# A change to a kernel

A Trainium2 kernel in raw Bass. Each change is traced through the code before it is run; then its result is given, and at the end why.

## The inputs

From the reference program:

~~~python
D_MODEL = 1024
BATCH = 1
SEQ = 256
DEPTH = 2
HEAD_DIM = 64
N_HEADS_A = 8
N_HEADS_B = 8
N_KV_B = 2
GQA_GROUP = N_HEADS_B // N_KV_B
DILATED_BRANCHES = ((128, 1), (512, 4), (2048, 16))
SWA_WINDOW = 128
BLK = 128
ROPE_THETA = 10000.0
D_FF = 3584
N_EXPERTS = 8
TOP_K = 2
RMS_EPS = 1e-5
WIDTH_A = N_HEADS_A * HEAD_DIM
WIDTH_B = N_HEADS_B * HEAD_DIM
KV_WIDTH_B = N_KV_B * HEAD_DIM
MIX_WIDTH = WIDTH_A + WIDTH_B
IN_SIZES = (WIDTH_A, WIDTH_A, WIDTH_A, WIDTH_B, KV_WIDTH_B, KV_WIDTH_B)
IN_WIDTH = sum(IN_SIZES)
IN_SPLITS = tuple(int(c) for c in np.cumsum(IN_SIZES)[:-1])
N_DENSE = (DEPTH + 1) // 2
N_MOE = DEPTH // 2
DEPTH_2 = 1
CTX_LEN = 256
GRID_W = 64
N_HEADS = 8
D_ATTN = N_HEADS * 2 * HEAD_DIM
D_HYENA = D_MODEL
SHORT_CONV = 3
FILTER_EMB = 33
FILTER_ORDER = 64
DECAY_TARGET = 1e-2
FAST_DECAY_PCT = 0.3
SLOW_DECAY_PCT = 1.5
D_FF_2 = 2816
Q_BLOCK = 128
N_MOD = 9
N_PROJ = 3 * D_HYENA + 3 * D_ATTN + 2 * D_MODEL
EPS = 1e-6
_drawn_inputs = setup_inputs
def setup_inputs(seed=0):
    out = dict(first_inputs(seed))
    for name, value in second_inputs(seed + 1).items():
        if name != "x":
            out[name + "_2"] = value
    return out
def setup_inputs(seed=0):
    import zlib
    import numpy as np
    out = dict(_drawn_inputs(seed))
    spreads = {}
    factors = {'mix_norm_a': 3.757,
     'mix_norm_b': 3.913,
     'sinks': 4.783,
     'ffn_norm': 3.191,
     'final_norm': 2.795,
     'b_ada_2': 3.733,
     'norm_g_2': 4.8,
     'hy_conv_b_2': 36.881,
     'filt_b1_2': 4.479,
     'filt_b2_2': 4.377,
     'filt_b3_2': 3.135,
     'filt_freq_2': 8.0,
     'lambda_k1_2': 24.632,
     'subln_g_2': 64.0,
     'lambda_q2_2': 3.835,
     'lambda_k2_2': 6.613}
    for name, (base, spread) in spreads.items():
        noise = np.random.default_rng([zlib.crc32(name.encode()), seed]).standard_normal(out[name].shape)
        drawn = base * np.exp(spread * noise) if base else spread * noise
        out[name] = jnp.asarray(drawn.astype(out[name].dtype))
    for name, factor in factors.items():
        out[name] = (out[name] * factor).astype(out[name].dtype)
    return out
~~~

## The kernel

This version passes the check below. Parts that the changes do not touch are left out, as marked.

~~~python
import math
from contextlib import ExitStack
import numpy as np
import concourse.bass as bass
from concourse import mybir
F32 = mybir.dt.float32
F32R = mybir.dt.float32r
I32 = mybir.dt.int32
U32 = mybir.dt.uint32
ALU = mybir.AluOpType
ACT = mybir.ActivationFunctionType
X = mybir.AxisListType.X
P = 128
SEQ = 256
D = 1024
KC = D // P
TILES = SEQ // P
HD = 64
THETA = 10000.0
FF = 3584
FF2 = 2816
NE = 8
QKV = 2304
BW = 512
FB = 256
NB1 = FF // FB
NB2 = FF2 // FB
NADA = 9 * D // BW
SCALE = HD ** -0.5
LAM_INIT = 0.8 - 0.6 * math.exp(-0.3 * 0)
NEG = -1.0e30
MAGIC = 1.5 * 2.0 ** 23
C1, C2 = 6.28125, float(np.float32(2 * math.pi - 6.28125))
# ... lines 34 to 39 stand in the diff
    parts["ident"] = np.eye(P)
    parts["ones"] = np.ones((P, P))
    i = np.arange(L)[:, None]
    j = np.arange(L)[None, :]
# ... lines 44 to 52 left out
    parts["inv"] = np.broadcast_to(inv, (P, HD // 2))
    sel = np.zeros((P, 2 * P))
    sel[0::32, :P] = 1
    sel[1::32, P:] = 1
# ... lines 57 to 62 stand in the diff
    inv2 = np.float32(THETA) ** (-np.arange(0, half, 2, dtype=np.float32) / np.float32(half))
    t = np.arange(L)
    ang = np.stack([(t // 64).astype(np.float32)[:, None] * inv2, (t % 64).astype(np.float32)[:, None] * inv2], 1)
# ... lines 66 to 71 left out
    tt = t[:, None]
# ... lines 73 to 109 left out
def build(nc, t, out, AT1, N1, AT2, N2):
    ctx = ExitStack()
    with ctx:
        def sb(name, shape, dt=F32):
            return ctx.enter_context(nc.sbuf_tensor(name, shape, dt))
        def sem(name):
            return ctx.enter_context(nc.semaphore(name))
        x = sb("x", [P, TILES, D])
        cs = sb("cs", [P, TILES, D])
        with nc.sbuf_tensor("hTR", [P, KC, SEQ], F32R) as hTR:
            pass
        hT = sb("hT", [P, KC, SEQ])
        with nc.sbuf_tensor("hcTR", [P, KC, SEQ], F32R) as hcTR:
            pass
        hcT = sb("hcT", [P, KC, SEQ])
        with nc.sbuf_tensor("xnR", [P, TILES, D], F32R) as xnR:
            pass
        xn = sb("xn", [P, TILES, D])
        with nc.sbuf_tensor("ringL", [P, 2, KC, BW], F32R) as ringL:
            pass
        ringA = sb("ringA", [P, 2, KC, BW])
        with nc.sbuf_tensor("ringH", [P, 2, KC // 2, BW], F32R) as ringH:
# ... lines 132 to 153 left out
        small = sb("small", [P, 512])
        idx8 = sb("idx8", [P, TILES, 8], U32)
        gates = sb("gates", [P, NE, TILES])
        slots = sb("slots", [P, NE, TILES])
# ... lines 158 to 163 stand in the diff
        with nc.sbuf_tensor("arenaR", [P, AR_N], F32R) as arenaR:
            pass
        with nc.sbuf_tensor("xs", [P, 2, KC, SEQ], F32R) as xs:
# ... lines 167 to 170 left out
        As = sb("As", [P, 2, 2, KC // 2, BW], F32R)
# ... lines 172 to 174 left out
        def ar(off, *shape):
            n = int(np.prod(shape))
            assert off + n <= AR_N, (off, n)
            v = arena[:, off:off + n]
            if len(shape) == 1:
                return v
            if len(shape) == 2:
                return v.rearrange("p (a b) -> p a b", a=shape[0])
            return v.rearrange("p (a b c) -> p a b c", a=shape[0], b=shape[1])
        vec_row = arow[:, :, :].rearrange("p w n -> p (w n)")
        qkT = ar(0, 14, SEQ)
        S = [ar(3584, 4, 384), ar(5120, 4, 384)]
# ... lines 187 to 197 left out
        by_rows = lambda v: v.rearrange("p k n -> p (k n)").rearrange("p (q n) -> p q n", q=FB // P)
        def down_home(p, b):
# ... lines 200 to 209 stand in the diff
        sgW, hhW = (hT[:, k:k + 4, :].rearrange("p k n -> p (k n)").rearrange("p (t n) -> p t n", t=TILES) for k in (0, 4))
        KF = ar(0, 5, D)
        c2 = ar(5120, N2)
# ... lines 213 to 233 left out
        split_c = [xnR[:, :, :].rearrange("p t n -> p (t n)").rearrange("p (k n) -> p k n", k=KC), hcTR]
# ... lines 235 to 248 left out
        ps = ctx.enter_context(nc.psum_tensor("ps", [P, 8, 512], F32))
        def k1(name):
            o, n = AT1[name]
            return c1[:, o:o + n]
# ... lines 253 to 255 left out
        ident = k1("ident")
        ones = k1("ones")
        ident_in, consts_in, vecs_in, ctx_in, rows_in, pos_in = (sem(n) for n in ("ident_in", "consts_in", "vecs_in", "ctx_in", "rows_in", "pos_in"))
# ... lines 259 to 268 left out
        x_ready, x_tile, eps_ready = sem("x_ready"), sem("x_tile"), sem("eps_ready")
        pn_std, pn_xn, pn_tp, pn_hi, pn_lo = (sem(n) for n in ("pn_std", "pn_xn", "pn_tp", "pn_hi", "pn_lo"))
        nrm_std, nrm_xn, nt_tp, nt_act, nt_dve = (sem(n) for n in ("nrm_std", "nrm_xn", "nt_tp", "nt_act", "nt_dve"))
        pj_act, pj_dve = sem("pj_act"), sem("pj_dve")
        silu_done, h_ready, tp_done, hdT_ready, down_done, acc_free = (sem(n) for n in ("silu_done", "h_ready", "tp_done", "hdT_ready", "down_done", "acc_free"))
# ... lines 274 to 276 left out
        xs_high, xs_split, xr_high, xr_split, xg_high, xg_split = (sem(n) for n in ("xs_high", "xs_split", "xr_high", "xr_split", "xg_high", "xg_split"))
        gcol_ready = sem("gcol_ready")
        rope_ready, qt_tp, qt_act, qt_dve = (sem(n) for n in ("rope_ready", "qt_tp", "qt_act", "qt_dve"))
# ... lines 280 to 288 stand in the diff
        lam_ready, sl_sq, sl_std = sem("lam_ready"), sem("sl_sq"), sem("sl_std")
# ... lines 290 to 296 stand in the diff
        out_done = sem("out_done")
        a, b, s, f, ja, jd, q, xc = 0, 0, 0, 0, 0, 0, 0, 0
        ph = {}
        A_LANDED, TILES_THROUGH, landed, through = [], [], [[0, 0], [0, 0]], 0
# ... lines 301 to 359 left out
        XR = {n: i + 1 for i, n in enumerate(["out0", "dense", "out1", "moe", "final", "ff0c", "ff0x"])}
        SQ = {n: i + 1 for i, n in enumerate(["ff0c", "final", "ff0c_out", "mixc", "ff0x_out", "mixx"])}
        PN, at = {}, dict(std=0, xn=0, tp=0, hi=0, lo=0)
# ... lines 363 to 384 left out
        def pairs(eng, nb, first=0, straight=False):
            lo, hi = first // 2, nb // 2
# ... lines 387 to 398 left out
        def blocks(eng, nb, body, head=1):
# ... lines 400 to 412 left out
        def ffn_count(p, T, e, i, u, tt, back=0):
            return e * (2 * p["nb"]) + i * 4 + (2 * u + (tt + 1) * (2 // T) - 2 * back + p["s"])
        def thru(p, T, e, i, u, tt, back=0):
# ... lines 416 to 428 left out
            def done(self, ins):
                ins.then_inc(self.sm, 1)
                self.n += 1
                self.eng.wait_ge(self.sm, self.n)
# ... lines 433 to 459 left out
                def A(n, i, u):
                    a0 = p["a"] + u
                    for h in range(2):
                        if isinstance(i, int) and i == 0 and a0 - 2 not in SPLIT:
                            half_free(a0, h)
                        else:
                            sp.wait_ge(A_split, e * (2 * nb) + i * 4 + (2 * (p["q"] + u) - 3 + h))
                        sl = slice(4 * h, 4 * h + 4)
                        sp.dma_start(ringA[:, a0 % 2, sl, 0:FB], w2d(wg)[:, sl, bass.ds(n * FB, FB)]).then_inc(A_full[a0 % 2][h], 16)
                        sp.dma_start(ringA[:, a0 % 2, sl, FB:BW], w2d(wu)[:, sl, bass.ds(n * FB, FB)]).then_inc(A_full[a0 % 2][h], 16)
# ... lines 470 to 500 left out
                def A(e, i, u):
                    a0 = p["a"] + u
                    for h in range(2):
                        if isinstance(e, int) and e == 0 and isinstance(i, int) and i == 0:
                            half_free(a0, h)
                        else:
                            sp.wait_ge(A_split, e * (2 * nb) + i * 4 + (2 * (p["q"] + u) - 3 + h))
                        sl = slice(4 * h, 4 * h + 4)
                        sp.dma_start(ringA[:, a0 % 2, sl, :], w2d((wg, wu)[u](e))[:, sl, bass.ds(i * BW, BW)]).then_inc(A_full[a0 % 2][h], 16)
# ... lines 510 to 616 left out
        def _(pe):
            mm = nc.tensor.matmul
            tr = nc.tensor.transpose
            def idle_products(n):
                for _ in range(n):
                    mm(ps[:, 0, :], ident, c1[:, 0:BW], start=True, stop=True)
# ... lines 623 to 637 left out
            def turn_rows(nm, tt, hf):
                p = PN[nm]
                pe.wait_ge(pn_xn, p["xn"] + (2 * hf + tt if p["mixed"] else tt) + 1)
                for j in range(4):
                    last = tr(ps[:, rows_bank(nm, tt, hf), j * P:(j + 1) * P], tokens(nm)[:, tt, (4 * hf + j) * P:(4 * hf + j + 1) * P], ident)
                last.then_inc(pn_tp, 1)
# ... lines 644 to 787 left out
            moe = ph["moe"]
            def gate_or_up(e, i, u, h, T, lhs, ready, rows_split_):
                for tt in range(T):
                    bank = u if T == 1 else 2 * u + tt
# ... lines 792 to 826 left out
            def down_part(e, i, u, T, weights=None, qs=range(2)):
                first = isinstance(i, int) and i == 0 and u == 0
# ... lines 829 to 850 left out
            def gather_first():
                pe.wait_ge(sel_ready, 1)
                for half in range(2):
                    for k in range(4):
                        for tt in range(TILES):
                            o = (4 * half + k) * P
                            last = mm(ps[:, 6 + half, k * P:(k + 1) * P], xn[:, tt, o:o + P], sel[:, tt, :], start=tt == 0, stop=tt == TILES - 1)
# ... lines 858 to 895 stand in the diff
                    if not u and not lead:
                        turn_pair(e, i - 1)
                    gate_or_up(e, i, u, 1, 1, lambda l, tt, k: xgs[:, l, k, :], 2 * e + 1, xg_split)
# ... lines 899 to 905 stand in the diff
                        down_part(e, i, 1, 1, last_home)
# ... lines 907 to 911 left out
            def spread_row(n, bank=1):
# ... lines 913 to 921 left out
                else:
                    for q, (g, who) in enumerate(GATE_OF[m]):
                        pe.wait_ge(spread_copied, units_before(n) + q)
                        mm(ps[:, bank, :], k1("pick")[:, who * P:(who + 1) * P], arow[:, n % 2, :], start=True, stop=True).then_inc(spread, 1)
# ... lines 926 to 939 left out
            def heads(l):
                def head(h):
# ... lines 942 to 945 left out
                def turn_heads(c):
                    pe.wait_ge(rope_ready, 3 * l + (1 if c < 8 else 2 if c < 12 else 3))
                    before = c // 2 - 1 if c < 8 else 3 if c < 10 else c // 2
# ... lines 949 to 1068 left out
            before, c0 = k1("before"), 2 * NE
# ... lines 1070 to 1074 left out
            last.then_inc(slot_mm, 1)
            spread_row(16, 5)
            spread_row(17, 4)
            pe.wait_ge(most_ready, 2)
            with pe.If(pe.value_load(most[0:1, 0:1], min_val=0, max_val=SEQ) < CAP + 1):
                gather_first()
                expert(0)
# ... lines 1082 to 1105 stand in the diff
                a0 = p["a"] + q // 2
                if q >= 2:
# ... lines 1108 to 1115 left out
            def filter_layer(j):
# ... lines 1117 to 1120 left out
                mm(ps[0:64, 2, 0:SEQ], flt[0:kk, 64 * j:64 * j + 64], rhs, start=True, stop=True).then_inc(f_mm, 1)
# ... lines 1122 to 1266 left out
            def gates_part(n):
                p, tile, half = ph["gt2"], n // 2, n % 2
                tt, bank = tile % 2, 1 + 2 * (tile % 2)
# ... lines 1270 to 1342 left out
        def _(pool):
            G = nc.gpsimd
            ch = Chain(pool, pool_step)
            ch.done(G.memset(blank, 0.0))
# ... lines 1347 to 1352 stand in the diff
                last = G.tensor_tensor(modT[:, j, :, :], modT[:, j, :, :], vcol[:, 2, 8 * m:8 * m + 8].unsqueeze(2).broadcast_to([P, KC, 2]), ALU.add)
            ch.done(last)
            for j in range(3):
                for who in range(2):
                    ch.done(G.tensor_scalar(adaS[:, j, who, :], modT[:, 2 * j + 1, :, who], 1.0, None, ALU.add))
# ... lines 1358 to 1368 stand in the diff
                pool.dma_start(vec_row, t["b_ada_2"][bias * D:(bias + 1) * D].partition_broadcast(P)).then_inc(gain_in, 16)
                pool.wait_ge(gain_in, 32 * w + 16)
# ... lines 1371 to 1378 left out
                pool.sem_inc(mods_ready, 1)
        @block.scalar
        def _(act):
# ... lines 1382 to 1462 left out
            def feed(p, T, e=0, ahead=False, head=1, leads=True, drains=True, before=None, within=None, split_rows=None, early=False):
# ... lines 1464 to 1556 left out
            def down_high(e, i, u, dst=None, back=1):
# ... lines 1558 to 1563 left out
                A(Bs[:, :, 0, :] if dst is None else dst, ringB[:, b0 % 2, :, :], ACT.Copy).then_inc(B_high, 1)
# ... lines 1565 to 1577 left out
            def context_high(h):
                act.wait_ge(nt_act, 4 * (call["ff0c"] + 1))
                act.wait_ge(nt_dve, 4 * (call["ff0c"] + 1))
                A(split_c[0][:, 4 * h:4 * h + 4, :], hcT[:, 4 * h:4 * h + 4, :], ACT.Copy).then_inc(xs_high, 1)
            def rows_part(e, h):
# ... lines 1583 to 1591 stand in the diff
                    if n == 0 and final:
                        act.wait_ge(gathered, 2 * NE)
                    if n in (0, 1) and final:
# ... lines 1595 to 1597 left out
                def body(i, u, last):
# ... lines 1599 to 1604 left out
                    if last and final:
# ... lines 1606 to 1608 left out
                        act.wait_ge(tile_done, e * (2 * NB1) + nxt[0] * 4 + TILES_THROUGH[ph["moe"]["a"] - 1])
# ... lines 1610 to 1639 left out
            def mod_cols(j, who):
                return lambda k: adaS[:, j, who, k:k + 1], lambda k: modT[:, 2 * j, k, who:who + 1]
# ... lines 1642 to 1770 left out
            act.wait_ge(most_ready, 2)
# ... lines 1772 to 1778 left out
            with act.Else():
                act.wait_ge(pn_lo, PN["ffn1"]["lo"] + 2)
# ... lines 1781 to 1787 left out
            def acc_squares(nm, *turned):
                act.wait_ge(*turned)
# ... lines 1790 to 1812 stand in the diff
                    nc.scalar.preload_act_table(ACT.Silu)
            def context_end(n):
                if n == 1:
# ... lines 1816 to 1822 stand in the diff
            stats(call["mixx"], [(x_ready, XR["ff0x"])], lambda tt: x[:, tt, :], eps=1e-6)
            def context_out(q):
                n, tt = q // 2, q % 2
                act.wait_ge(tile_done, ph["kvc"]["td"] + q + 1)
                A((Vc if n < 2 else Kc)[:, tt, (n % 2) * BW:(n % 2 + 1) * BW], ps[:, tt, :], ACT.Copy).then_inc(pj_act, 1)
# ... lines 1828 to 1830 left out
            def filter_decay(tt):
                if tt:
                    act.wait_ge(f_h, tt)
                A(decay, k2("absdelta"), ACT.Exp, scale=k2("negt")[:, tt:tt + 1]).then_inc(f_dec, 1)
# ... lines 1835 to 1899 left out
            def weigh(n):
# ... lines 1901 to 1903 left out
                for m in range(2):
                    last = A(E2[:, n % 2, m, :], ps[:, 4 + 2 * (n % 2) + m, :], ACT.Exp, bias=small[:, 400 + 2 * (n % 2) + m:401 + 2 * (n % 2) + m],
                             scale=SCALE, accum_out=small[:, 404 + 2 * (n % 2) + m:405 + 2 * (n % 2) + m])
# ... lines 1907 to 1998 left out
        def _(dve):
# ... lines 2000 to 2079 left out
            def feed(p, T, e=0, ahead=False, head=1, leads=True, drains=True, after=None, within=None, split_rows=None, settles=True, early=False):
                nb = p["nb"]
                def hidden(i, u):
                    for tt in range(T):
                        buf = tt if T == 2 else u
                        dve.wait_ge(hd_high, ffn_count(p, T, e, i, u, tt))
                        flat = lambda v: v.rearrange("p a b -> p (a b)")
                        V.tensor_tensor(flat(hds[:, buf, 1, :, :]), ps[:, 2 + tt, 0:FB], f32(flat(hds[:, buf, 0, :, :])), ALU.subtract).then_inc(hdT_ready, 2 // T)
                def body(i, u, last):
                    if not (leads and isinstance(i, int) and i == 0 and u == 0):
                        hidden(*((i, 0) if u else (i - 1, 1)))
                    if within and isinstance(i, int):
                        within(2 * i + u)
                    nxt = (i + 1, 0) if u else (i, 1)
                    if early and isinstance(i, int) and i == 0 and u == 0:
                        dve.wait_ge(A_high, 2 * (p["q"] + 1) + 1)
                        V.tensor_tensor(Bs[:, :, 1, :], by_rows(ringA[:, (p["a"] + 1) % 2, 0:4, :]), f32(Bs[:, :, 0, :]), ALU.subtract).then_inc(A_split, 1)
                    elif not last or ahead:
                        A_parts(p, e, *nxt, 0)
                    if last and split_rows:
                        split_rows(0)
                    if last and drains:
                        dve.wait_ge(B_high, e * nb + i * 2 + (p["b"] + u + 1))
                        hi, lo = down_home(p, p["b"] + u)
                        V.tensor_tensor(lo, ringB[:, (p["b"] + u) % 2, :, :], f32(hi), ALU.subtract).then_inc(B_low, 1)
                    for tt in range(T):
                        buf = tt if T == 2 else u
                        dve.wait_ge(silu_done, ffn_count(p, T, e, i, u, tt))
                        v = ffn_count(p, T, e, i, u, tt, 3 - T)
                        if started(v):
                            dve.wait_ge(tp_done, v)
                        V.tensor_tensor(hh[:, buf, :], sg[:, buf, :], ps[:, buf, FB:BW], ALU.mult).then_inc(h_ready, 2 // T)
                    if not last or ahead:
                        A_parts(p, e, *nxt, 1)
                    if last and split_rows:
                        split_rows(1)
                    if last and drains:
                        hidden(i, u)
                    else:
                        dve.wait_ge(B_high, e * nb + i * 2 + (p["b"] + u + 1))
                        V.tensor_tensor(Bs[:, :, 1, :], ringB[:, (p["b"] + u) % 2, :, :], f32(Bs[:, :, 0, :]), ALU.subtract).then_inc(B_low, 1)
                    if after and isinstance(i, int):
                        after(2 * i + u)
                blocks(dve, nb, body, head)
                if drains and settles:
                    dve.wait_ge(down_done, e * (2 * nb) + (p["s"] + 2 * nb))
            def unit_low(e, i, u, h):
                A_parts(ph["moe"], e, i, u, h)
            def part_low(e, i, u, T, bank=2):
                flat = lambda v: v.rearrange("p a b -> p (a b)")
                for tt in range(T):
                    buf = u if T == 1 else tt
                    dve.wait_ge(hd_high, ffn_count(ph["moe"], T, e, i, u, tt))
                    V.tensor_tensor(flat(hds[:, buf, 1, :, :]), ps[:, bank if T == 1 else tt, 0:FB], f32(flat(hds[:, buf, 0, :, :])), ALU.subtract).then_inc(hdT_ready, 2 // T)
            def pair_low(e, i):
                dve.wait_ge(hd_high, ffn_count(ph["moe"], 1, e, i, 1, 0))
                V.tensor_tensor(hds[:, :, 1, :, :], ps[:, 2, :].rearrange("p (u q c) -> p u q c", u=2, q=2), f32(hds[:, :, 0, :, :]), ALU.subtract).then_inc(hdT_ready, 4)
            def gate_times_up(e, i, T):
                p = ph["moe"]
                for tt in range(T):
# ... lines 2140 to 2144 left out
                    flat = lambda w: w[:, :, :].rearrange("p u n -> p (u n)")
                    V.tensor_tensor(flat(hh) if T == 1 else hhW[:, tt, :], flat(sg) if T == 1 else sgW[:, tt, :], ps[:, 1 if T == 1 else 2 + tt, :], ALU.mult).then_inc(h_ready, 4 // T)
            def down_low(e, i, u, dst=None):
                p = ph["moe"]
                dve.wait_ge(B_high, e * NB1 + i * 2 + (p["b"] + u + 1))
                hi, lo = (Bs[:, :, 0, :], Bs[:, :, 1, :]) if dst is None else dst
# ... lines 2151 to 2168 stand in the diff
                    last = V.scalar_tensor_tensor(at[:, tt, :], k1("iota")[:, 0:NE], float(P), slots[:, :, tt], ALU.mult, ALU.add)
                last.then_inc(placed, 1)
                dve.wait_ge(placed, 1)
                for j in range(2 * TILES):
                    last = V.scalar_tensor_tensor(hit[:, j, :], k1("iota")[:, 0:NE], ixf[:, j % 2, j // 2:j // 2 + 1], at[:, j % 2, :], ALU.is_equal, ALU.mult)
                last.then_inc(placed, 1)
                dve.wait_ge(placed, 2)
# ... lines 2176 to 2191 stand in the diff
            def expert(e):
                first, final = isinstance(e, int) and e == 0, isinstance(e, int) and e == NE - 1
# ... lines 2194 to 2220 stand in the diff
                        part_low(e, i, 0, 1)
# ... lines 2222 to 2228 stand in the diff
                    if last and not final:
                        rows_part(e + 1, 0)
# ... lines 2231 to 2241 left out
                blocks(dve, NB1, body, 3)
                if final:
                    dve.wait_ge(down_done, e * (2 * NB1) + (ph["moe"]["s"] + 2 * NB1))
# ... lines 2245 to 2257 stand in the diff
                ch.done(V.reciprocal(rr[:, 0:2], std[:, 0:2]))
                for tt in range(TILES):
                    last = V.scalar_tensor_tensor(xn[:, tt, :], src(tt), rr[:, tt:tt + 1], gateG[:, g, :], ALU.mult, ALU.mult)
                if signal:
                    last.then_inc(acc_free, 1)
                    dve.wait_ge(acc_free, signal)
                else:
                    ch.done(last)
                V.tensor_tensor(stream[:, :, :], stream[:, :, :], xn[:, :, :], ALU.add).then_inc(x_ready, 1)
# ... lines 2267 to 2288 left out
            def mod_cols(j, who):
                return dict(scale=lambda k: adaS[:, j, who, k:k + 1], bias=lambda k: modT[:, 2 * j, k, who:who + 1])
# ... lines 2291 to 2305 left out
            for l in range(2):
# ... lines 2307 to 2358 left out
                kind = lambda g: "dil" if g < 2 else "win"
# ... lines 2360 to 2470 left out
                V.tensor_scalar(small[:, 320:328], k1("iota")[:, 0:NE], ixf[:, tt, 0:1], small[:, 310 + tt:311 + tt], ALU.is_equal, ALU.mult)
                ch.done(V.tensor_scalar(small[:, 328:336], k1("iota")[:, 0:NE], ixf[:, tt, 1:2], small[:, 312 + tt:313 + tt], ALU.is_equal, ALU.mult))
                ch.done(V.tensor_tensor(gates[:, :, tt], small[:, 320:328], small[:, 328:336], ALU.add))
                ch.done(V.tensor_scalar(chosen[:, tt, :], k1("iota")[:, 0:NE], ixf[:, tt, 0:1], None, ALU.is_equal))
                ch.done(V.scalar_tensor_tensor(chosen[:, tt, :], k1("iota")[:, 0:NE], ixf[:, tt, 1:2], chosen[:, tt, :], ALU.is_equal, ALU.add))
            dve.sem_inc(rt_ready, 1)
            dve.wait_ge(slot_mm, 1)
# ... lines 2478 to 2481 left out
            V.tensor_reduce(small[:, 344:345], ps[:, 0, c0 + 2 * NE:c0 + 3 * NE], X, ALU.max).then_inc(most_ready, 1)
            dve.wait_ge(most_ready, 1)
            V.tensor_copy(most[:, :], small[:, 344:345]).then_inc(most_ready, 1)
            dve.wait_ge(most_ready, 2)
# ... lines 2486 to 2492 stand in the diff
                    rows_part(0, h)
                unit_low(0, 0, 0, 1)
                expert(0)
# ... lines 2496 to 2504 stand in the diff
                    def body(i, u, last):
                        nxt = (i + 1, 0) if u else (i, 1)
# ... lines 2507 to 2517 left out
                    dve.wait_ge(down_done, e * (2 * NB1) + (p["s"] + 2 * NB1))
                    dve.wait_ge(acc_free, e + 1)
                    V.tensor_copy(gcol, gates[:, bass.ds(e, 1), :].rearrange("p o t -> p (o t)")).then_inc(gcol_ready, 1)
# ... lines 2521 to 2523 left out
                    last.then_inc(acc_free, 1)
# ... lines 2525 to 2529 left out
                all_tokens(NE - 1)
# ... lines 2531 to 2556 stand in the diff
            def context_end(n):
                if n == 0:
                    post("ff0c_out", acc, 1, cs, ph["ff0c"]["f"] + 1)
# ... lines 2560 to 2566 stand in the diff
            dve.wait_ge(x_ready, XR["ff0x"])
            norm(call["mixx"], "mixx", x, dst=hT, **mod_cols(1, 0))
            wait((c2_in, 16), (filt_in, 16 * 7))
            fa, fk, fr = flt[0:64, 512:768], flt[0:64, 768:1024], decay[0:64, 0:256]
            for j in range(3):
# ... lines 2572 to 2574 left out
                dve.sem_inc(f_arg, 1)
            nf = k2("notfirst")
            for tt in range(TILES):
# ... lines 2578 to 2581 left out
                if tt:
                    V.tensor_tensor(decay, hs[:, 1, :], hd[:, 1, :], ALU.add).then_inc(f_h, 1)
                    V.tensor_tensor(ha[:, 1, :], hs[:, 1, :], hd[:, 1, :], ALU.subtract).then_inc(f_h, 1)
# ... lines 2585 to 2780 left out
                    last = V.tensor_scalar(hT[:, j, tt * P:(tt + 1) * P], ps[:, 2 * tt, j * P:(j + 1) * P], cols["scale"](j), cols["bias"](j), ALU.mult, ALU.add)
# ... lines 2782 to 2835 left out
~~~

## The check

Each version is built for the chip and then run in the instruction-level simulator with its race detector on. The run must end, and the outputs must be finite and agree with the reference within bounds. A version can fail by a data race, a semaphore race, a deadlock, NaN or inf, wrong values, a read of memory that it has not written, or a refusal by the build. The simulator fills memory that was never written with NaN and refuses most reads of bytes that still belong to an earlier tile.

## Change 1, to the kernel above

~~~diff
--- before.py
+++ after.py
@@ -34,6 +34,8 @@
 C3 = float(2 * math.pi - C1 - C2)
 PI_IN = 3.1415925
 CAP = P
+SKIP = 2 * SEQ
+NROWS = 2 * SKIP + P
 def shape_constants():
     L = SEQ
     parts = {}
@@ -57,6 +59,7 @@
     parts["pick"] = sel
     parts["iota"] = np.broadcast_to(np.arange(P), (P, P))
     parts["before"] = np.triu(np.ones((P, P)), 1)
+    parts["row"] = np.arange(P)[:, None] + P * np.arange(2 * TILES)[None, :]
     first = {k: v for k, v in parts.items()}
     parts = {}
     half = HD // 2
@@ -158,6 +161,10 @@
         most = sb("most", [P, 1], I32)
         place = sb("place", [P, 2 * TILES], U32)
         taken = nc.dram_tensor("taken", ((NE + 1) * P, D), F32, kind="Internal").ap()
+        results = nc.dram_tensor("results", (NROWS, D), F32, kind="Internal").ap()
+        owner = nc.dram_tensor("owner", ((NE + 1) * P, 2), U32, kind="Internal").ap()
+        mine = sb("mine", [P, 2 * TILES, 2], U32)
+        slot_of = sb("slot_of", [P, NE + 1, 2], U32)
         AR_N = 18688
         with nc.sbuf_tensor("arena", [P, AR_N], F32) as arena:
             pass
@@ -200,10 +207,9 @@
             return by_rows(xs[:, 0, :, :] if p["name"] == "ff0x" else hTR[:, :, :]), by_rows(ringH[:, b % 2, :, :])
         last_home = [by_rows(As[:, 1, r, :, :]) for r in range(2)]
         xgT = ar(0, KC, P)
-        ye = arenaR[:, 1024:1024 + D], hTR[:, 0:4, :].rearrange("p k n -> p (k n)")
+        ye = ar(1024, D)
         sel = ar(2048, TILES, P)
-        selg = ar(2304, TILES, P)
-        selT = arenaR[:, 2560:2560 + TILES * P].rearrange("p (t s) -> p t s", t=TILES)
+        returned = ar(4096, 2, TILES * D)
         chosen = ar(2816, TILES, NE)
         xrow = xn[:, 0, :]
         blank = ar(18192, 256)
@@ -280,9 +286,9 @@
         sc_done, nm_ready, e_ready, p_ready = (sem(n) for n in ("sc_done", "nm_ready", "e_ready", "p_ready"))
         pt_done, pt_act, pt_dve, pv_done, o_done = (sem(n) for n in ("pt_done", "pt_act", "pt_dve", "pv_done", "o_done"))
         rt_done, rt_ready, rt_exp = sem("rt_done"), sem("rt_ready"), sem("rt_exp")
-        slot_mm, most_ready, col_ready, sel_ready, selg_ready = (sem(n) for n in ("slot_mm", "most_ready", "col_ready", "sel_ready", "selg_ready"))
+        slot_mm, most_ready, col_ready, sel_ready = (sem(n) for n in ("slot_mm", "most_ready", "col_ready", "sel_ready"))
         cleared, placed, put, rows_back = (sem(n) for n in ("cleared", "placed", "put", "rows_back"))
-        gathered, xg_ready, selg_tp, selgT_ready, mixed_back, added = (sem(n) for n in ("gathered", "xg_ready", "selg_tp", "selgT_ready", "mixed_back", "added"))
+        gathered, xg_ready, named, unnamed, gcol_kept, scattered, results_in = (sem(n) for n in ("gathered", "xg_ready", "named", "unnamed", "gcol_kept", "scattered", "results_in"))
         f_mm, f_arg, f_sin, f_dec, f_h = (sem(n) for n in ("f_mm", "f_arg", "f_sin", "f_dec", "f_h"))
         k_mm, k_copied, rn_mm, rn_read = sem("k_mm"), sem("k_copied"), sem("rn_mm"), sem("rn_read")
         z_used, ut_tp, ut_copied, u_mm, y_ready, i_mm, i_used = (sem(n) for n in ("z_used", "ut_tp", "ut_copied", "u_mm", "y_ready", "i_mm", "i_used"))
@@ -290,7 +296,6 @@
         s2_mm, s2_max, s2_exp, s2_p, s2_tp, s2_pt, s2_pv, s2_o = (sem(n) for n in ("s2_mm", "s2_max", "s2_exp", "s2_p", "s2_tp", "s2_pt", "s2_pv", "s2_o"))
         gates_open = sem("gates_open")
         y_mixed = sem("y_mixed")
-        y_high = sem("y_high")
         xh_high, xh_low, z_first, i_lin, u_high, u_split = (sem(n) for n in ("xh_high", "xh_low", "z_first", "i_lin", "u_high", "u_split"))
         o_scaled, ot_tp, ot_hi, ot_lo = (sem(n) for n in ("o_scaled", "ot_tp", "ot_hi", "ot_lo"))
         wo_std, x_mixed, pn_plain, fin_std, x_out, gated, acc_half, squared = (sem(n) for n in ("wo_std", "x_mixed", "pn_plain", "fin_std", "x_out", "gated", "acc_half", "squared"))
@@ -858,38 +863,17 @@
                     last.then_inc(gathered, 1)
             def turn_taken(e):
                 pe.wait_ge(rows_back, 16 * e)
-                if not isinstance(e, int) or e >= 2:
-                    pe.wait_ge(added, 2 * e - 2)
+                pe.wait_ge(xg_ready, 2 * e)
                 for half in range(2):
                     for k in range(4):
                         o = (4 * half + k) * P
                         last = tr(ps[:, 6 + half, k * P:(k + 1) * P], xrow[:, o:o + P], ident)
                     last.then_inc(gathered, 1)
-            def scatter(e, tt):
-                if tt == 0:
-                    pe.wait_ge(acc_free, e + (moe["f"] + 1))
-                    if not isinstance(e, int) or e < NE - 1:
-                        pe.wait_ge(xg_ready, 2 * e + 4)
-                final = isinstance(e, int) and e == NE - 1
-                if final != bool(tt):
-                    pe.wait_ge(added, 2 * e + tt)
-                bank = 2 if final and tt else 6
-                for half in range(2):
-                    for q in range(2):
-                        last = mm(ps[:, bank + half, :], selT[:, tt, :], ye[q][:, half * 512:(half + 1) * 512], start=q == 0, stop=q == 1)
-                last.then_inc(mixed_back, 1)
             def expert(e):
                 first, final = isinstance(e, int) and e == 0, isinstance(e, int) and e == NE - 1
                 def after(n):
-                    if n in (2, 3) and not first:
-                        scatter(e - 1, n - 2)
-                    if n == NB1 - 2:
-                        pe.wait_ge(selg_ready, e + 1)
-                        for tt in range(TILES):
-                            last = tr(ps[:, 3, tt * P:(tt + 1) * P], selg[:, tt, :], ident)
-                        last.then_inc(selg_tp, 1)
-                        if not final:
-                            turn_taken(e + 1)
+                    if n == NB1 - 2 and not final:
+                        turn_taken(e + 1)
                 def body(i, u, last):
                     lead = first and isinstance(i, int) and i == 0
                     gate_or_up(e, i, u, 0, 1, lambda l, tt, k: xgs[:, l, k, :], 2 * e + 1, xg_split)
@@ -899,7 +883,6 @@
                     if last and final:
                         down_part(e, i - 1, u, 1, qs=(0,))
                         turn_part(e, i, 0, 1)
-                        pe.wait_ge(selgT_ready, e + 1)
                         turn_part(e, i, 1, 1, 3, False)
                         down_part(e, i - 1, u, 1, qs=(1,))
                         down_part(e, i, 0, 1, down_home(moe, moe["b"]))
@@ -1082,24 +1065,19 @@
                 with pe.Fori(1, NE - 1) as e:
                     expert(e)
                 expert(NE - 1)
-                idle_products(2)
-                for tt in range(TILES):
-                    scatter(NE - 1, tt)
             with pe.Else():
                 with pe.Fori(0, NE - 1) as e:
                     all_tokens(e)
                 all_tokens(NE - 1)
             def x_rows(n):
-                if n in (1, 2):
+                if n in (2, 3):
                     for hf in range(2):
-                        turn_rows("ff0x", n - 1, hf)
+                        turn_rows("ff0x", n - 2, hf)
             def x_rows_out(n):
-                if n == 1:
-                    pe.wait_ge(x_ready, XR["moe"])
-                if n in (2, 3):
-                    pe.wait_ge(pn_hi, PN["ff0x"]["hi"] + n - 1)
-                    pe.wait_ge(pn_lo, PN["ff0x"]["lo"] + n - 1)
-            feed(ph["ff0c"], lambda l, tt, k: split_c[l][:, k, tt * P:(tt + 1) * P], 2, ready=2 * ph["ff0c"]["xc"] + 1, xsm=xs_split, head=2, drains=False, after=x_rows, turns_free=x_rows_out)
+                if n in (3, 4):
+                    pe.wait_ge(pn_hi, PN["ff0x"]["hi"] + n - 2)
+                    pe.wait_ge(pn_lo, PN["ff0x"]["lo"] + n - 2)
+            feed(ph["ff0c"], lambda l, tt, k: split_c[l][:, k, tt * P:(tt + 1) * P], 2, ready=2 * ph["ff0c"]["xc"] + 1, xsm=xs_split, head=3, drains=False, after=x_rows, turns_free=x_rows_out)
             feed(ph["ff0x"], lambda l, tt, k: split_x[l][:, k, tt * P:(tt + 1) * P], 2, ready=2 * ph["ff0x"]["xc"] + 1, xsm=xs_split, leads=False)
             def context_tile(q):
                 p, tt = ph["kvc"], q % 2
@@ -1347,6 +1325,12 @@
             pool.wait_ge(o_done, 4)
             for g in range(NE + 1):
                 pool.dma_start(taken[g * P:(g + 1) * P, :].rearrange("p (a b) -> p a b", a=4), blank.unsqueeze(1).broadcast_to([P, 4, 256])).then_inc(cleared, 16)
+            for g in range(2 * TILES):
+                pool.dma_start(results[g * P:(g + 1) * P, :].rearrange("p (a b) -> p a b", a=4), blank.unsqueeze(1).broadcast_to([P, 4, 256])).then_inc(cleared, 16)
+            pool.wait_ge(consts_in, 16)
+            ch.done(G.memset(slot_of[:, :, :].bitcast(F32), 0.0))
+            ch.done(G.tensor_scalar(slot_of[:, :, 0], k1("row")[:, 0:1].broadcast_to([P, NE + 1]), float(2 * SKIP), None, ALU.add))
+            pool.dma_start(owner.rearrange("(e s) c -> s e c", s=P), slot_of[:, :, :]).then_inc(unnamed, 16)
             pool.wait_ge(vt_copied, 1)
             pool.wait_ge(spread_copied, units_before(16))
             for m, j in COL_OF.items():
@@ -1358,11 +1342,23 @@
                     last = G.tensor_tensor(adaS[:, j, who, :], adaS[:, j, who, :], vcol[:, 0, 48 + 16 * j:56 + 16 * j], ALU.mult)
                 ch.done(last)
             pool.sem_inc(mods_ready, 1)
-            pool.wait_ge(cleared, 16 * (NE + 1))
+            pool.wait_ge(cleared, 16 * (NE + 1 + 2 * TILES))
             pool.wait_ge(pn_xn, PN["ffn1"]["xn"] + 2)
-            pool.wait_ge(placed, 4)
+            pool.wait_ge(placed, 6)
             for j in range(2 * TILES):
                 pool.indirect_dma_start(out=taken[:, :], out_offset=bass.IndirectOffsetOnAxis(ap=place[:, j:j + 1], axis=0), in_=xn[:, j % 2, :], in_offset=None).then_inc(put, 16)
+            pool.wait_ge(unnamed, 16)
+            for j in range(2 * TILES):
+                pool.indirect_dma_start(out=owner[:, :], out_offset=bass.IndirectOffsetOnAxis(ap=place[:, j:j + 1], axis=0), in_=mine[:, j, :], in_offset=None).then_inc(named, 16)
+            pool.wait_ge(named, 16 * 2 * TILES)
+            pool.dma_start(slot_of[:, :, :], owner.rearrange("(e s) c -> s e c", s=P)).then_inc(scattered, 16)
+            pool.wait_ge(scattered, 16)
+            for e in range(NE):
+                pool.wait_ge(acc_free, ph["moe"]["f"] + e + 1)
+                pool.indirect_dma_start(out=results[:, :], out_offset=bass.IndirectOffsetOnAxis(ap=slot_of[:, e, 0:1], axis=0), in_=ye, in_offset=None).then_inc(scattered, 16)
+            pool.wait_ge(scattered, 16 * (NE + 1))
+            for choice in range(2):
+                pool.dma_start(returned[:, choice, :].rearrange("p (t n) -> p t n", t=TILES), results[choice * SEQ:(choice + 1) * SEQ, :].rearrange("(t p) n -> p t n", p=P)).then_inc(results_in, 16)
             pool.wait_ge(spread_copied, units_before(NADA))
             pool.wait_ge(pn_lo, PN["ff0x"]["lo"] + 2)
             for w, (gain, bias, rows_, fac) in enumerate(((1, 2, (0, 1), 0.5), (3, 5, (2,), 1.0), (5, 8, (3,), 0.5))):
@@ -1583,9 +1579,11 @@
                 act.wait_ge(xg_ready, 2 * e + (h + 1))
                 A(xgs[:, 0, 4 * h:4 * h + 4, :], xgT[:, 4 * h:4 * h + 4, :], ACT.Copy).then_inc(xg_high, 1)
             def keep_y(e):
+                act.wait_ge(scattered, 16 * e + 16)
+                A(small[:, 354:355], slot_of[:, bass.ds(e, 1), 1].bitcast(F32), ACT.Copy).then_inc(gcol_kept, 1)
+                act.wait_ge(gcol_kept, e + 1)
                 act.wait_ge(down_done, e * (2 * NB1) + (ph["moe"]["s"] + 2 * NB1))
-                act.wait_ge(selgT_ready, e + 1)
-                A(ye[0], ps[:, 4:6, :].rearrange("p a b -> p (a b)"), ACT.Copy, scale=small[:, 354:355]).then_inc(y_high, 1)
+                A(ye, ps[:, 4:6, :].rearrange("p a b -> p (a b)"), ACT.Copy, scale=small[:, 354:355]).then_inc(acc_free, 1)
             def expert(e):
                 first, final = isinstance(e, int) and e == 0, isinstance(e, int) and e == NE - 1
                 def before(n):
@@ -1790,23 +1788,23 @@
                 act.wait_ge(down_done, ph[nm]["s"] + 2 * NB2)
                 squares(lambda tt: ps[:, 4 + 2 * tt:6 + 2 * tt, :].rearrange("p a b -> p (a b)"), 1, 1e-6)
             def x_rows(n):
-                if n == 1:
+                if n == 2:
                     act.wait_ge(x_ready, XR["moe"])
                     squares(lambda tt: x[:, tt, :], 1, 1e-5, lambda tt, q: x_tok[:, tt, :])
-                if n in (2, 3):
-                    tt = n - 2
+                if n in (3, 4):
+                    tt = n - 3
                     scale, shift = mod_cols(0, 0)
                     act.wait_ge(pn_tp, PN["ff0x"]["tp"] + 2 * tt + 1)
                     for j in range(4):
                         last = A(hT[:, j, tt * P:(tt + 1) * P], ps[:, 2, j * P:(j + 1) * P], ACT.Identity, scale=scale(j), bias=shift(j))
                     last.then_inc(pn_hi, 1)
-                if n == 3:
+                if n == 4:
                     act.wait_ge(pn_hi, PN["ff0x"]["hi"] + 2)
                     act.wait_ge(pn_lo, PN["ff0x"]["lo"] + 2)
                     for h in range(2):
                         A(split_x[0][:, 4 * h:4 * h + 4, :], hT[:, 4 * h:4 * h + 4, :], ACT.Copy).then_inc(xs_high, 1)
             def x_stats(n):
-                if n == 1:
+                if n == 2:
                     for tt in range(TILES):
                         tile_stats("ff0x", tt, x, [(x_ready, XR["final"])])
                         tile_root(tt, tt + 1, D, 1e-6)
@@ -1816,7 +1814,7 @@
                     acc_squares("ff0c", pn_tp, PN["ff0x"]["tp"] + 4)
                 if n == 2:
                     stats(call["mixc"], [(x_ready, XR["ff0c"])], lambda tt: cs[:, tt, :], eps=1e-6)
-            feed(ph["ff0c"], 2, ahead=True, head=2, drains=False, before=x_rows, within=x_stats)
+            feed(ph["ff0c"], 2, ahead=True, head=3, drains=False, before=x_rows, within=x_stats)
             feed(ph["ff0x"], 2, head=2, leads=False, before=context_end)
             chunks(call["mixc"], *mod_cols(1, 1), hcT)
             acc_squares("ff0x", nt_tp, 8 * (call["mixc"] + 1))
@@ -2151,18 +2149,13 @@
                 V.tensor_tensor(lo, ringB[:, (p["b"] + u) % 2, :, :], f32(hi), ALU.subtract).then_inc(B_low, 1)
             def acc(tt):
                 return ps[:, 4 + 2 * tt:6 + 2 * tt, :].rearrange("p a b -> p (a b)")
-            def one_hot(e, n, gated):
-                flat = lambda v: v[:, bass.ds(e, 1), :].rearrange("p o t -> p (o t)")
-                pcol, gcol = (small[:, 346:348], small[:, 348:350]) if gated else (small[:, 350:352], small[:, 352:354])
-                V.tensor_copy(pcol, flat(slots))
-                V.tensor_copy(gcol, flat(gates)).then_inc(col_ready, 1)
-                dve.wait_ge(col_ready, n)
+            def first_selection():
+                pcol = small[:, 350:352]
+                V.tensor_copy(pcol, slots[:, 0, :]).then_inc(col_ready, 1)
+                dve.wait_ge(col_ready, 1)
                 for tt in range(TILES):
-                    if gated:
-                        last = V.tensor_scalar(selg[:, tt, :], k1("iota"), pcol[:, tt:tt + 1], gcol[:, tt:tt + 1], ALU.is_equal, ALU.mult)
-                    else:
-                        last = V.tensor_scalar(sel[:, tt, :], k1("iota"), pcol[:, tt:tt + 1], None, ALU.is_equal)
-                last.then_inc(selg_ready if gated else sel_ready, 1)
+                    last = V.tensor_scalar(sel[:, tt, :], k1("iota"), pcol[:, tt:tt + 1], None, ALU.is_equal)
+                last.then_inc(sel_ready, 1)
             def places():
                 at, hit, to = small[:, 400:416].rearrange("p (t e) -> p t e", t=TILES), small[:, 416:448].rearrange("p (j e) -> p j e", j=2 * TILES), small[:, 448:452]
                 for tt in range(TILES):
@@ -2176,16 +2169,15 @@
                 V.tensor_reduce(to, hit, X, ALU.add).then_inc(placed, 1)
                 dve.wait_ge(placed, 3)
                 V.tensor_copy(place[:, :], to).then_inc(placed, 1)
+                V.tensor_copy(mine[:, :, 1].bitcast(F32), small[:, 310:314])
+                V.tensor_scalar(small[:, 452:453], small[:, 344:345], float(CAP), float(SKIP), ALU.is_gt, ALU.mult).then_inc(placed, 1)
+                dve.wait_ge(placed, 5)
+                V.tensor_scalar(mine[:, :, 0], k1("row"), small[:, 452:453], None, ALU.add).then_inc(placed, 1)
             def dispatch(e):
                 for half in range(2):
                     dve.wait_ge(gathered, 2 * e + (half + 1))
                     g = vcol[:, 0, 24 + 4 * half:28 + 4 * half].unsqueeze(2).broadcast_to([P, 4, P])
                     V.tensor_tensor(xgT[:, 4 * half:4 * half + 4, :], ps[:, 6 + half, :].rearrange("p (k s) -> p k s", k=4), g, ALU.mult).then_inc(xg_ready, 1)
-            def add(e, tt):
-                dve.wait_ge(mixed_back, 2 * e + (tt + 1))
-                b = 2 if tt and isinstance(e, int) and e == NE - 1 else 6
-                V.tensor_tensor(x[:, tt, :], x[:, tt, :], ps[:, b:b + 2, :].rearrange("p a b -> p (a b)"), ALU.add).then_inc(added, 1)
-                dve.wait_ge(added, 2 * e + (tt + 1))
             def rows_part(e, h):
                 dve.wait_ge(xg_high, 2 * e + (h + 1))
                 V.tensor_tensor(xgs[:, 1, 4 * h:4 * h + 4, :], xgT[:, 4 * h:4 * h + 4, :], f32(xgs[:, 0, 4 * h:4 * h + 4, :]), ALU.subtract).then_inc(xg_split, 1)
@@ -2194,27 +2186,15 @@
                 def after(n):
                     if n in (0, 1) and final:
                         context_low(n)
-                    if n == 2 and not first:
-                        add(e - 1, 0)
                     if n == 3 and first:
                         places()
-                    if n == 4:
-                        if not first:
-                            dve.wait_ge(selg_tp, e)
-                        one_hot(e, e + 2, True)
                     if n == NB1 - 2 and not final:
                         dispatch(e + 1)
                 def body(i, u, last):
                     lead = first and isinstance(i, int) and i == 0
                     nxt = (i + 1, 0) if u else (i, 1)
-                    if isinstance(i, int) and i == 1 and u == 0 and not first:
-                        y_low(e - 1)
-                    if last:
-                        gate_sums(e)
                     if not u and not lead:
                         pair_low(e, i - 1)
-                    if isinstance(i, int) and i == 2 and u == 0 and not first:
-                        add(e - 1, 1)
                     if last and final:
                         gate_times_up(e, i, 1)
                         down_low(e, i, 0, down_home(ph["moe"], ph["moe"]["b"]))
@@ -2222,7 +2202,6 @@
                         down_low(e, i, 1, last_home)
                         part_low(e, i, 1, 1, 3)
                         unit_low(e, *nxt, 0)
-                        y_low(e)
                         unit_low(e, *nxt, 1)
                         return
                     unit_low(e, *nxt, 0)
@@ -2245,13 +2224,6 @@
             def context_low(h):
                 dve.wait_ge(xs_high, 2 * ph["ff0c"]["xc"] + h + 1)
                 V.tensor_tensor(hcTR[:, 4 * h:4 * h + 4, :], hcT[:, 4 * h:4 * h + 4, :], f32(split_c[0][:, 4 * h:4 * h + 4, :]), ALU.subtract).then_inc(xs_split, 1)
-            def gate_sums(e):
-                dve.wait_ge(selg_tp, e + 1)
-                V.tensor_reduce(small[:, 354:355], ps[:, 3, 0:TILES * P], X, ALU.add)
-                V.tensor_scalar(selT[:, :, :].rearrange("p a b -> p (a b)"), ps[:, 3, 0:TILES * P], 0.0, None, ALU.is_gt).then_inc(selgT_ready, 1)
-            def y_low(e):
-                dve.wait_ge(y_high, e + 1)
-                V.scalar_tensor_tensor(ye[1], ps[:, 4:6, :].rearrange("p a b -> p (a b)"), small[:, 354:355], f32(ye[0]), ALU.mult, ALU.subtract).then_inc(acc_free, 1)
             def post(name, src, g, stream, signal):
                 dve.wait_ge(nrm_std, SQ[name])
                 dve.wait_ge(mods_ready, 4)
@@ -2486,7 +2458,7 @@
             p = ph["moe"]
             gcol = small[:, 340:342]
             with dve.If(dve.value_load(most[0:1, 0:1], min_val=0, max_val=SEQ) < CAP + 1):
-                one_hot(0, 1, False)
+                first_selection()
                 unit_low(0, 0, 0, 0)
                 dispatch(0)
                 for h in range(2):
@@ -2496,9 +2468,6 @@
                 with dve.Fori(1, NE - 1) as e:
                     expert(e)
                 expert(NE - 1)
-                for tt in range(TILES):
-                    add(NE - 1, tt)
-                dve.wait_ge(added, TILES * NE)
             with dve.Else():
                 places()
                 def all_tokens(e):
@@ -2531,26 +2500,33 @@
                 dve.wait_ge(acc_free, 1 + NE)
                 for h in range(2):
                     context_low(h)
-            dve.sem_inc(x_ready, 1)
             def x_rows(n):
                 if n == 0:
+                    for choice in range(2):
+                        dve.wait_ge(results_in, 16 * (choice + 1))
+                        last = V.tensor_tensor(flat_x, flat_x, returned[:, choice, :], ALU.add)
+                        if choice == 0:
+                            ch.done(last)
+                    last.then_inc(x_ready, 1)
+                if n == 1:
                     dve.wait_ge(nrm_std, SQ["final"])
                     ch.done(V.reciprocal(rr[:, 0:2], std[:, 0:2]))
                     for tt in range(TILES):
                         last = V.scalar_tensor_tensor(x[:, tt, :], x[:, tt, :], rr[:, tt:tt + 1], fnrow[:, :], ALU.mult, ALU.mult)
                     last.then_inc(x_ready, 1)
-                if n in (1, 2):
-                    tt, m = n - 1, mod_cols(0, 0)
+                if n in (2, 3):
+                    tt, m = n - 2, mod_cols(0, 0)
                     dve.wait_ge(pn_tp, PN["ff0x"]["tp"] + 2 * tt + 2)
                     for j in range(4):
                         last = V.tensor_scalar(hT[:, 4 + j, tt * P:(tt + 1) * P], ps[:, 3, j * P:(j + 1) * P], m["scale"](4 + j), m["bias"](4 + j), ALU.mult, ALU.add)
                     last.then_inc(pn_lo, 1)
-                if n == 3:
+                if n == 4:
                     for h in range(2):
                         dve.wait_ge(xs_high, 2 * ph["ff0x"]["xc"] + h + 1)
                         V.tensor_tensor(hTR[:, 4 * h:4 * h + 4, :], hT[:, 4 * h:4 * h + 4, :], f32(split_x[0][:, 4 * h:4 * h + 4, :]), ALU.subtract).then_inc(xs_split, 1)
+            flat_x = x[:, :, :].rearrange("p t n -> p (t n)")
             def x_scale(n):
-                if n == 1:
+                if n == 2:
                     dve.wait_ge(x_ready, XR["final"])
                     for tt in range(TILES):
                         tile_scale("ff0x", tt, x, tt + 1)
@@ -2560,7 +2536,7 @@
                 if n == 1:
                     dve.wait_ge(x_ready, XR["ff0c"])
                     scaled("mixc", cs)
-            feed(ph["ff0c"], 2, ahead=True, head=2, drains=False, after=x_rows, within=x_scale)
+            feed(ph["ff0c"], 2, ahead=True, head=3, drains=False, after=x_rows, within=x_scale)
             feed(ph["ff0x"], 2, head=2, leads=False, after=context_end)
             chunks(call["mixc"], dst=hcT, **mod_cols(1, 1))
             post("ff0x_out", acc, 0, x, ph["ff0x"]["f"] + 1)
~~~

### Trace

1. The diff in order.
   - Constants: SKIP = 512, NROWS = 1152, and a `row` table of 4 columns.
   - Memory: DRAM `results` and `owner`, SBUF `mine` and `slot_of`. `ye` becomes one F32 view at arena 1024..2047. `returned` is at arena 4096..8191. `selg` and `selT` go.
   - Semaphores: `selg_ready`, `selg_tp`, `selgT_ready`, `mixed_back`, `added`, `y_high` go. `named`, `unnamed`, `gcol_kept`, `scattered`, `results_in` come.
   - PE: `scatter`, the gate transposes (bank 3) and the closing idle products go. `turn_taken` waits on `xg_ready`. The ff0c hooks move one block later, with head 3.
   - Pool: clears results, builds `owner`, scatters `ye` eight times, loads `returned` with two DMAs.
   - ACT: `keep_y` reads its gate from `slot_of` and increments `acc_free`; its ff0c hooks shift by one.
   - DVE: `first_selection`, two more `placed` increments, no `add`, `gate_sums` or `y_low`; `x_rows(0)` adds the two halves of `returned` to x.

2. Space and semaphores. Per partition the growth is 16 + 32 + 72 = 120 bytes. Six semaphores leave and five arrive. Neither gives a reason for refusal.

3. Are the row numbers right? `row` holds p + 128j for j = 0..3. In `places`, j % 2 is the tile and j // 2 the choice, so row = 256·choice + 128·tile + p. This matches `results[choice * SEQ:(choice + 1) * SEQ]` viewed as `(t p) n`. The gates are `small[:, 310:314]`; the routing code reads 310 + tt and 312 + tt, which is 310 + j. Unowned slots hold 1024 + p, at most 1151, and NROWS is 1152. The overflow case adds 512, giving 512..1023. Rows 0..511 are all cleared by four blocks of 128. Indices and bounds hold.

4. Is `mine` written before the Pool reads it? `placed` counts 1, 2, 3, then 4 at the `place` copy. The gate copy carries no increment, but it precedes the `small[:, 452:453]` instruction on the strict-FIFO Vector queue. That instruction makes 5, `dve.wait_ge(placed, 5)` orders its pointer scalar, and the `row` instruction makes 6. `pool.wait_ge(placed, 6)` therefore follows the whole series.

5. `owner` and `slot_of`. The Pool chains the memset and the index write with `ch.done`, then issues the initial `owner` store, incrementing `unnamed`. `pool.wait_ge(unnamed, 16)` precedes the four naming scatters. `pool.wait_ge(named, 16 * 2 * TILES)` asks for all 64 before the readback. The readback cannot overwrite `slot_of` while the store reads it, because that store has completed. The readback brings `scattered` to 16, and the Pool waits for it. An empty slot keeps gate 0.

6. Can the expert handshake hang or race?
   - e = 0: ACT waits `scattered` 16, copies the gate, waits `gcol_kept` 1 and `down_done`, writes `ye`, and raises `acc_free` to f + 1. The Pool then scatters, reaching 32.
   - e = 1: ACT waits 32, so `ye` and column 354 are free. A middle trip, e = 4, waits 80, the readback plus scatters 0..3.
   - e = 7: ACT waits 128; the last scatter makes 144 = 16·9, as the Pool expects.
   - Only one scatter is in flight at a time, so no mixture of partial increments can meet these waits. Shared writes to rows 1024 + p are ordered too. `places` runs at block 3 of expert 0, before the first `keep_y` can need it, so no cycle appears.

7. Removed PE and DVE waits. `turn_taken(e)` waits `xg_ready` 2e, the two increments of each earlier dispatch. For e = 1 that is 2, so DVE has finished reading banks 6 and 7; for e = 7 it is 14. With `scatter` gone nobody else in these printed parts uses those banks in between. Bank 3 loses its gate transpose and its reader together, so `turn_part(..., 3, False)` no longer needs `selgT_ready`. `acc_free` still gains one per expert, now from ACT. The later DVE increment, in `post("ff0c_out", ...)`, comes after `results_in`, hence after expert 7.

8. Does the shift of ff0c hooks close a cycle? DVE after(0) raises `x_ready` to the "moe" count; ACT before(2) waits for it. DVE after(1) waits `nrm_std` and writes the final rows, which ACT within(2) awaits. PE turns at 2 and 3; the evacuations are ACT at 3 and 4 and DVE at 2 and 3. The last split is at block 4, inside a head of three pairs (0..5). The relations are those of a uniform one-block shift. `flat_x` is assigned before `feed` calls the closure.

9. `returned` covers arena 4096..8191, and `c2 = ar(5120, N2)` begins inside it. Does the c2 load overlap in time? Its issuing lines are left out, so the question stays undecided and does not carry the verdict.

10. The loading of `returned` has these lines:
    `for choice in range(2):` with `pool.dma_start(returned[:, choice, :]..., results[...]).then_inc(results_in, 16)`.
    The Pool has no wait between trip 0 and trip 1. Both DMAs can be in flight, and both increment `results_in`, from 0 to 32 in total.

11. The consumer is `dve.wait_ge(results_in, 16 * (choice + 1))`. Trip 0 waits for 16 and reads `returned[:, 0, :]`; trip 1 waits for 32 and reads `returned[:, 1, :]`. Does 16 name the first DMA? The Trainium skill's page on DMA says that a DMA's count comes from up to sixteen engines finishing independently, and that two in-flight DMAs on one semaphore can let a wait for the first pass early. For example, 12 engine completions of DMA 0 and 4 of DMA 1 also make 16, while four engines' share of choice 0 is missing.

12. Could the shared Pool queue close that? The same page says that placing two DMAs on one queue does not order their completions. The wait for 32 is sound, but it stands after the first addition. `ch.done(last)` orders only the two additions. Other multi-DMA counts printed here either ask for the whole total (`named` 64, `cleared` 208) or wait between issues (`gain_in`, `32 * w + 16`). Nothing orders the first `results_in` wait with the second DMA's increments.

13. Weighing. Index arithmetic, the expert handshake, the bank reuse and the shifted hooks close. The arena overlap with c2 remains a lesser possibility on unseen lines. The strongest finding is the wait for 16 on `results_in`, which increments of either DMA can meet. It exists on every run because both DMAs are issued back to back. The forecast is a report of a semaphore race at that wait, with a data race on `returned[:, 0, :]` as its companion.

Verdict before the run: it fails with a semaphore race (chance of passing: 17 in 100).

### Result

The version failed with a data race.

~~~text
RaceCondition: Single-core race (core 0)
WRITE(arena) without proper synchronization with prior op READ(As) which is PE instruction #6729, but this WRITE is only synchronized with PE instructions through #6714. The current op is SDMA packets on SWDGE queue 0 (qPoolDynamic) engines 0,1,2,3,4,5,6,7,8,9,10,11,12,13,14,15 (#31 on engine 0).
Prior Instruction I-6008 :  PE Matmult out=[dt.float32@ps_set+512:[[4096, 128], [1, 512]]] in=[dt.float32r@As_set:[[8192, 128], [1, 512]], dt.float32r@hcTR_set+128:[[2048, 128], [1, 128]]] start_tensor_calc=False stop_tensor_calc=False tile_size=(128, 128) tile_position=(0, 0) 
Current Instruction I-9967 :  PL DMACopy wait:S[scattered]>=144 out=[dt.float32@arena_set+4096:[[18688, 128], [1024, 2], [1, 1024]]] in=[dt.float32@results_set:[[1024, 128], [131072, 2], [1, 1024]]] queue=qPoolDynamic mode=Copy oob_is_err=True cce_op=AluOpType.bypass single_packet=False ant_dge_precooked=False  update:S[results_in]+=16
~~~

## Trying a fix

The message sets the first load of `returned` (choice 0, arena 4096..6143, after `scattered` 144) against PE matmul #6729, which reads `As` from its offset 0. The write knows PE only through #6714. The two names share bytes: `arena` is released at once, so a later tensor can lie inside it. The other operand, `hcTR`, makes this a ff0c product. The `scattered` wait covers expert 7, while PE runs on into ff0c, whose weight parts live in `As`. The fault was set off by `returned = ar(4096, 2, TILES * D)`. This repair takes 4096 elements that ff0c leaves alone until `x_ready`. `xgT` and `ye` fill arena 0..2047 and live beside the same working buffers; `hT` holds 2048 more, last read by expert 7's products before `down_done`. Waiting for ff0c instead would deadlock, since its blocks wait for x. Trace steps 10 to 12 found a further slip: 16 on `results_in` does not name the first load. Both additions must wait for 32.

~~~diff
--- before.py
+++ after.py
@@ -210,5 +210,5 @@
         ye = ar(1024, D)
         sel = ar(2048, TILES, P)
-        returned = ar(4096, 2, TILES * D)
+        returned = [ar(0, TILES * D), hT[:, :, :].rearrange("p k n -> p (k n)")]
         chosen = ar(2816, TILES, NE)
         xrow = xn[:, 0, :]
@@ -1359,5 +1359,5 @@
             pool.wait_ge(scattered, 16 * (NE + 1))
             for choice in range(2):
-                pool.dma_start(returned[:, choice, :].rearrange("p (t n) -> p t n", t=TILES), results[choice * SEQ:(choice + 1) * SEQ, :].rearrange("(t p) n -> p t n", p=P)).then_inc(results_in, 16)
+                pool.dma_start(returned[choice].rearrange("p (t n) -> p t n", t=TILES), results[choice * SEQ:(choice + 1) * SEQ, :].rearrange("(t p) n -> p t n", p=P)).then_inc(results_in, 16)
             pool.wait_ge(spread_copied, units_before(NADA))
             pool.wait_ge(pn_lo, PN["ff0x"]["lo"] + 2)
@@ -2504,6 +2504,6 @@
                 if n == 0:
                     for choice in range(2):
-                        dve.wait_ge(results_in, 16 * (choice + 1))
-                        last = V.tensor_tensor(flat_x, flat_x, returned[:, choice, :], ALU.add)
+                        dve.wait_ge(results_in, 32)
+                        last = V.tensor_tensor(flat_x, flat_x, returned[choice], ALU.add)
                         if choice == 0:
                             ch.done(last)
~~~

The old readers of both homes precede `down_done` or the last scatter, which the Pool has awaited. The first printed rewrites of `hT` come in the ff0c hooks, after `x_ready`. The single wait for 32 counts every increment of both loads, and no space is added. The risk is a left-out user of arena 0..2047 or `hT` in early ff0c, such as `x_tok` or `split_x`; both should likewise follow `x_ready`. A later fault may also have been hidden. Passing is more likely than not. Chance of passing: 73 in 100.

The patched version passed the check.

The patched version passed, so the overlap with `As` is gone and no second fault showed; it was not run on a chip. The patch cures the fault. The wait for 32 was not tested apart from the move, so the run does not prove it was needed. That both additions must wait for 32 was too strict: a semaphore for each load, or a Pool wait for 16 between the loads, would also order them. It gives up the first addition's overlap with the second load. That `x_tok` and `split_x` leave the new homes alone until `x_ready` was guessed from left-out lines.

## Why change 1 failed

The deciding rule is in the message: a write must be ordered behind earlier reads of its bytes, whatever name those reads use. Before the change, the printed lines had no DMA into this part of the arena at the end of the experts. The results reached x through PSUM and the Vector engine's `add`.

The second rule, for a wait on DMA increments that asks for at least a count, is that an increment it did not count must be ordered after the wait or after the increments it counted. The second load's increments were ordered after neither.

A chip could be harmed: nothing printed stops the load from replacing weights before PE reads them. The Trainium skill's architecture page calls unsynced concurrent access a real hazard.

The trace in hindsight. Step 9 went wrong. It quoted `returned` at "arena 4096..8191", asked only about `c2`, and left that undecided. It treated the arena as inhabited only by `ar(...)` views and never asked what `xs` and `As` lie on. The printed empty `with` bodies for `arena` and `arenaR`, then `xs` and `As`, together with the last expert's early `unit_low(e, *nxt, 0)`, pointed there. Step 6 checked the wait for 144 as a count of completed scatters, not on behalf of the new destination. Step 13 then ranked a race possible at one wait above an overlap it had not settled.

Steps 10 to 12 hold as reading: both loads increment `results_in`, and a count of 16 may not mean that the first has landed. The simulator stopped on another fault, so no run tested that one alone. The patched version lacks it, since both additions wait for 32.

To carry over. When a DMA gets a new destination inside a shared arena, list every differently named tensor laid over those bytes, and check that the DMA's wait covers every earlier read and write of them, including those of a next phase that was started early, and that later uses wait until the DMA's data has been read.
